# A change to a kernel

A Trainium2 kernel in raw Bass. Each change is traced through the code before it is run; then its result is given, and at the end why.

## The inputs

From the reference program:

~~~python
D_MODEL = 1024
BATCH = 1
SEQ = 256
DEPTH = 2
DEC_BATCH = 8
DEC_SEQ = 1
PAST_LEN = 2048
PAGE_SIZE = 128
HEAD_DIM = 64
D_A = 3 * D_MODEL // 8
D_B = D_MODEL // 4
D_C = D_MODEL - D_A - D_B
N_HEADS_B = D_B // HEAD_DIM
CONV_A = 3
CONV_C = 31
CHUNK = 128
D_IN = 3 * D_A + 2 * D_B + 2 * D_C
D_PLE = 256
D_FF = 11 * D_MODEL // 4
N_EXPERTS = 8
TOP_K = 2
D_EXPERT = 2 * D_MODEL
N_DENSE = (DEPTH + 1) // 2
N_MOE = DEPTH // 2
EPS = 1e-6
kernel_name = 'hybrid_conv_chunkmlp_conformer_decoder_step'
_drawn_inputs = setup_inputs
def setup_inputs(seed: int = 0) -> dict:
    key = jax.random.key(seed)
    ks = iter(jax.random.split(key, 40))
    f32 = jnp.float32
    def nrm(shape, scale):
        return jax.random.normal(next(ks), shape, f32) * scale
    def gain(shape):
        return 1.0 + nrm(shape, 0.05)
    return {
        'x_prompt': nrm((BATCH, SEQ, D_MODEL), 1.0),
        'x_sample': nrm((DEC_BATCH, DEC_SEQ, D_MODEL), 1.0),
        'state_conv_a': nrm((DEPTH, DEC_BATCH, CONV_A - 1, D_A), 1.0),
        'state_conv_c': nrm((DEPTH, DEC_BATCH, CONV_C - 1, D_C), 1.0),
        'p_prompt': nrm((DEPTH, BATCH, SEQ, D_PLE), 1.0),
        'p_sample': nrm((DEPTH, DEC_BATCH, DEC_SEQ, D_PLE), 1.0),
        'g_mix': gain((DEPTH, D_MODEL)),
        'w_in': nrm((DEPTH, D_MODEL, D_IN), D_MODEL ** -0.5),
        'w_conv_a': nrm((DEPTH, CONV_A, D_A), CONV_A ** -0.5),
        'w_s': nrm((DEPTH, N_HEADS_B, CHUNK, CHUNK), CHUNK ** -0.5),
        'b_s': 1.0 + nrm((DEPTH, N_HEADS_B, CHUNK), 0.1),
        'g_ln_b': gain((DEPTH, D_B)),
        'b_ln_b': nrm((DEPTH, D_B), 0.02),
        'w_conv_c': nrm((DEPTH, CONV_C, D_C), CONV_C ** -0.5),
        'b_conv_c': nrm((DEPTH, D_C), 0.02),
        'g_ln_c': gain((DEPTH, D_C)),
        'b_ln_c': nrm((DEPTH, D_C), 0.02),
        'g_out': gain((DEPTH, D_MODEL)),
        'w_o': nrm((DEPTH, D_MODEL, D_MODEL), D_MODEL ** -0.5),
        'g_ffn': gain((DEPTH, D_MODEL)),
        'w_ff_gate': nrm((N_DENSE, D_MODEL, D_FF), D_MODEL ** -0.5),
        'w_ff_up': nrm((N_DENSE, D_MODEL, D_FF), D_MODEL ** -0.5),
        'w_ff_down': nrm((N_DENSE, D_FF, D_MODEL), D_FF ** -0.5),
        'w_router': nrm((N_MOE, D_MODEL, N_EXPERTS), D_MODEL ** -0.5),
        'w_ex_gate': nrm((N_MOE, N_EXPERTS, D_MODEL, D_EXPERT), D_MODEL ** -0.5),
        'w_ex_up': nrm((N_MOE, N_EXPERTS, D_MODEL, D_EXPERT), D_MODEL ** -0.5),
        'w_ex_down': nrm((N_MOE, N_EXPERTS, D_EXPERT, D_MODEL), D_EXPERT ** -0.5),
        'g_ple': gain((DEPTH, D_MODEL)),
        'w_ple_gate': nrm((DEPTH, D_MODEL, D_MODEL), D_MODEL ** -0.5),
        'w_ple_proj': nrm((DEPTH, D_PLE, D_MODEL), D_PLE ** -0.5),
        'g_final': gain((D_MODEL,)),
    }
def setup_inputs(seed=0):
    import zlib
    import numpy as np
    out = dict(_drawn_inputs(seed))
    spreads = {}
    factors = {'b_ln_b': 2.878, 'b_ln_c': 2.879, 'g_ple': 5.619}
    for name, (base, spread) in spreads.items():
        noise = np.random.default_rng([zlib.crc32(name.encode()), seed]).standard_normal(out[name].shape)
        drawn = base * np.exp(spread * noise) if base else spread * noise
        out[name] = __import__('jax').numpy.asarray(drawn.astype(out[name].dtype))
    for name, factor in factors.items():
        out[name] = (out[name] * factor).astype(out[name].dtype)
    return out
~~~

## The kernel

This version passes the check below. Parts that the changes do not touch are left out, as marked.

~~~python
# ... lines 1 to 4 stand in the diff
F32R = mybir.dt.float32r
I32 = mybir.dt.int32
ALU = mybir.AluOpType
ACT = mybir.ActivationFunctionType
AX_X = mybir.AxisListType.X
P = 128
D_MODEL, SEQ, DEPTH, NB = 1024, 256, 2, 8
HEAD = 64
D_A, D_B = 3 * D_MODEL // 8, D_MODEL // 4
D_C = D_MODEL - D_A - D_B
TAPS_A, TAPS_C = 3, 31
D_PLE, D_FF, N_EXP, D_EXP = 256, 11 * D_MODEL // 4, 8, 2 * D_MODEL
EPS = 1e-6
T = SEQ + NB
KD = D_MODEL // P
CA, CB, CC = D_A // P, D_B // P, D_C // P
NHEAD = D_B // HEAD
CHUNKS = SEQ // P
KF, KE, KP = D_FF // P, D_EXP // P, D_PLE // P
TT = CHUNKS + 1
TOKS = [P] * CHUNKS + [NB]
CAP = 128
ROUNDS = -(-T // CAP)
UNITS = ROUNDS * N_EXP
WBLOCKS = 32
RING = 3
# ... lines 31 to 36 left out
SPLITS = 4
AHEAD = SPLITS - 1
# ... lines 39 to 43 left out
ONEHOT_Q = 3
INDEX_Q = 6
INDEXED_Q = 7
ROWS_Q = (28, DOWN_Q0 + 3)
# ... lines 48 to 53 stand in the diff
for _name, _n in (("g_mix", KD), ("g_ln_b", CB), ("b_ln_b", CB), ("b_conv_c", CC), ("g_ln_c", CC),
                  ("b_ln_c", CC), ("g_out", KD), ("g_ffn", KD), ("g_ple", KD), ("g_final", KD),
# ... lines 56 to 72 left out
BANKS = 4
# ... lines 74 to 86 left out
def dense_quarters(chunk):
    return min(NEED[chunk] + AHEAD, DENSE_Q)
def tail_quarters(k):
# ... lines 90 to 96 stand in the diff
        def sem(name):
            return ctx.enter_context(nc.semaphore(name))
        ring = sb("ring", [P, RING, WBLOCKS * P])
        whi = sb("whi", [P, SPLITS, QBLOCKS * P], F32R)
        wlo = sb("wlo", [P, SPLITS, QBLOCKS * P], F32R)
        gh_hi, gh_lo = (sb(f"gh_{x}", [P, KD, T], F32R) for x in ("hi", "lo"))
        hid_hi, hid_lo = (sb(f"hid_{x}", [P, KH, T], F32R) for x in ("hi", "lo"))
        p_hi, p_lo = (sb(f"p_{x}", [P, KP, T], F32R) for x in ("hi", "lo"))
        xg_hi, xg_lo = (g[:, :, :].rearrange("p c t -> p (c t)")[:, 0:KD * CAP].rearrange("p (c t) -> p c t", t=CAP)
                        for g in (gh_hi, gh_lo))
# ... lines 107 to 109 left out
        sq = sb("sq", [P, KD, T])
        pp = sb("pp", [P, KD, T])
        work = sb("work", [P, (KD + 2 * CB) * T])
# ... lines 113 to 123 left out
        rstd2 = sb("rstd2", [P, T])
# ... lines 125 to 127 left out
        ones = {d: sb(f"ones_{d}", [P, P]) for d in (D_MODEL, D_A, D_B, 1)}
        before = sb("before", [P, P])
        ident = sb("ident", [P, P])
        eps = sb("eps", [P, 1])
        iota = sb("iota", [P, CAP])
# ... lines 133 to 138 left out
        ntok = work[:, 0:TT * ROW].rearrange("p (j d) -> p j d", d=ROW)
        sq_row = sq[:, :, :].rearrange("p c t -> p (c t)")
        g_rows = [t[:, i, :] for t in (pe_in, sig, up, lnb) for i in range(2)]
        onehot = cv[:, :, :].rearrange("p c t -> p (c t)")[:, 0:TT * CAP].rearrange("p (j t) -> p j t", t=CAP)
# ... lines 143 to 151 stand in the diff
        htok = [up[:, :, :].rearrange("p b t -> p (b t)")[:, 0:512], vtok[:, :, :].rearrange("p b t -> p (b t)")]
        _s = [0]
        def cut(*shape):
            n = 1
            for k in shape:
                n *= k
            v = small[:, _s[0]:_s[0] + n]
            _s[0] += n
            return v if len(shape) == 1 else v.rearrange(
                "p (a b) -> p a b", b=shape[1]) if len(shape) == 2 else v.rearrange(
                "p (a b c) -> p a b c", b=shape[1], c=shape[2])
# ... lines 163 to 166 left out
        first = cut(TT, N_EXP)
        second = cut(TT, N_EXP)
        tmp8 = cut(TT, N_EXP)
        gate = cut(TT, N_EXP)
        top = cut(5, TT)
        place = cut(TT, UNITS + 1)
        member = cut(TT, UNITS + 1)
# ... lines 174 to 187 stand in the diff
            o = PAR[name][0] + i
            return par[:, l, o:o + 1]
# ... lines 190 to 192 left out
        consts = sem("consts_ready")
        loaded = [sem(f"layer_inputs_loaded_{l}") for l in range(DEPTH)]
        par_loaded = [sem(f"parameters_loaded_{l}") for l in range(DEPTH)]
        x_loaded = sem("x_loaded")
        landed = [sem(f"slot_landed_{i}") for i in range(RING)]
        tail_landed = sem("second_tail_slot_landed")
        dense = {n: sem(f"{n}_dense") for n in ("hi", "lo", "used")}
        tail = {n: sem(f"{n}_tail") for n in ("hi", "lo", "used")}
        acc_ready = sem("acc_ready")
        acc_evac = sem("acc_evacuated")
        dve_step = sem("dve_step")
        stored = sem("stored")
        flag_ready = sem("flag_ready")
        diag_ready = sem("diag_ready")
        diag_used = sem("diag_used")
        conv_0 = sem("first_chunk_convolved")
        L = [{n: sem(f"{n}_{l}") for n in (
            "gh_mix", "sq_mix", "ms", "root", "sigmoid_zc", "glu", "gelu", "taps",
            "mean", "centred", "squared", "variance", "root_v", "scaled", "ln_b", "vt", "vtok", "mixed",
            "y_c", "y_a", "y_b", "ys_sq", "y_ms", "y_root", "y_normed", "yn_hi", "yn", "sq_ffn",
            "gh_ple", "sq_ple", "sig_ple", "tails", "w_sT", "p_lo")} for l in range(DEPTH)]
# ... lines 214 to 223 stand in the diff
        block = ctx.enter_context(nc.Block())
        @block.sync
        def _(sp):
# ... lines 227 to 286 left out
        def _(pool):
# ... lines 288 to 294 stand in the diff
            pool.memset(apad[:, :, 0:TAPS_A - 1], 0.0).then_inc(consts, 1)
# ... lines 296 to 304 stand in the diff
            pool.affine_select(out=ident[:, :], in_=ident[:, :], compare_op=ALU.not_equal, fill=1.0,
                               base=0, pattern=[[-1, P]], channel_multiplier=1).then_inc(consts, 1)
            pool.affine_select(out=before[:, :], in_=before[:, :], compare_op=ALU.is_gt, fill=0.0,
                               base=0, pattern=[[1, P]], channel_multiplier=-1).then_inc(consts, 1)
            pool.affine_select(out=lt8[:, :, :], in_=lt8[:, :, :], compare_op=ALU.is_gt, fill=0.0,
                               base=0, pattern=[[1, N_EXP], [-1, N_EXP]], channel_multiplier=0).then_inc(consts, 1)
            for l in range(DEPTH):
# ... lines 312 to 331 left out
                pool.nop().then_inc(S["tails"], 1)
# ... lines 333 to 338 stand in the diff
                                        in_offset=bass.IndirectOffsetOnAxis(ap=slot_tok[:, 0:1], axis=0)).then_inc(
                                            M["rows_landed"], 16)
            def move_rows(first, end):
                with pool.Fori(first, end) as u:
                    pool.wait_ge(M["slot_tok"], u + 1)
                    pool.wait_ge(M["rows_turned"], 2 * u + 2)
# ... lines 345 to 373 stand in the diff
            pool.wait_ge(stored, 16 * (5 * DEPTH + 2))
# ... lines 375 to 396 left out
        def rank_and_gather(pe):
# ... lines 398 to 412 left out
            for half in range(2):
                for c in range(4):
                    k = half * 4 + c
                    for j in range(TT):
                        mm = pe.matmul(bank[XG_BANK[half]][:, c * CAP:(c + 1) * CAP], ntok[:, j, k * P:(k + 1) * P],
                                       onehot[:, j, :], start=(j == 0), stop=(j == TT - 1))
                mm.then_inc(M["rows_turned"], 1)
# ... lines 420 to 425 stand in the diff
                for c in range(4):
                    k = half * 4 + c
# ... lines 428 to 437 stand in the diff
                    pe.wait_ge(S["hexp_lo"], NG * u + n)
                pe.wait_ge(S["htok"], NG * u + (n + 1))
                for i in range(4):
# ... lines 441 to 447 stand in the diff
                    if q < 4 and q % 2 == 0:
                        pe.wait_ge(S["xg_lo"], 2 * u + (q // 2 + 1))
                    elif q < DOWN_Q0 and r == 0:
# ... lines 451 to 457 left out
                    for i in range(2):
# ... lines 459 to 466 left out
                        if i == 0:
                            mm.then_inc(S["used"], 1)
                        pe.matmul(out[:, :], xh, wlo[:, pos, cols_], start=False, stop=False)
                        mm = pe.matmul(out[:, :], xl, whi[:, pos, cols_], start=False, stop=(k == last))
                        if k == last:
# ... lines 472 to 481 stand in the diff
                        turn_rows(half)
        @block.tensor
        def _(pe):
# ... lines 485 to 491 stand in the diff
                        pe.wait_ge(acc_evac, c - BANKS + 1)
                    out = bank[c % BANKS][:, 0:T]
                    for k in range(len(hi)):
                        q, w = divmod(at[0], QBLOCKS)
                        if w == 0:
                            pe.wait_ge(S["lo"], q + 1)
                        if i == 0 and waits:
                            pe.wait_ge(waits, k + 1)
                        wh, wl = block_of(S, q, w)
                        mm = pe.matmul(out, wh, hi[k], start=(k == 0), stop=False)
                        if w == 0:
                            mm.then_inc(S["used"], 1)
# ... lines 504 to 510 stand in the diff
                for k, s in enumerate(srcs):
                    if waits:
                        pe.wait_ge(waits[0], waits[1] + k)
                    mm = pe.matmul(out[:, 0:T], ones[d][:, :], s, start=(k == 0), stop=(k == len(srcs) - 1))
                mm.then_inc(signal, 1)
# ... lines 516 to 520 left out
            for l in range(DEPTH):
# ... lines 522 to 581 left out
                if l == 0:
                    hids = both(hid_hi, hid_lo, KH)
                    project(B["ff"], KF, *ghs, S["gh_ffn"])
                    project(B["down"], KD, *hids, S["hid"])
                    project(B["ff2"], KF, *ghs)
# ... lines 587 to 615 stand in the diff
                if q % QUARTERS == 0:
                    act.wait_ge(landed[s % RING], u * (16 * UNIT_SLOTS // RING) + 16 * (s // RING + 1 + PRE_MOE // RING))
                act.wait_ge(S["used"], UNIT_Q * u + (q + 2))
                nc.scalar.activation(whi[:, q % SPLITS, :], quarter_at(q), ACT.Copy).then_inc(S["hi"], 1)
            def gathered_high(half):
                return nc.scalar.activation(xg_hi[:, half * 4:half * 4 + 4, :].rearrange("p c t -> p (c t)"),
                                            bank[XG_BANK[half]][:, :], ACT.Copy)
            if first == 0:
# ... lines 624 to 630 stand in the diff
                    if r == 2 and 1 <= n <= NG:
                        act.wait_ge(S["turned"], NG * u + n)
                        nc.scalar.activation(hexp_hi[:, 4 * n - 4:4 * n, :].rearrange("p c t -> p (c t)"),
                                             bank[4][:, :], ACT.Copy).then_inc(S["hexp_hi"], 1)
                    high(u, q + AHEAD)
                    if q < 2:
                        result_rows(act, u, q)
                    if q == 2:
# ... lines 639 to 655 stand in the diff
        def last_rows(act, units):
            for half in range(2):
                result_rows(act, units, half)
        @block.scalar
        def _(act):
# ... lines 661 to 697 left out
            for l in range(DEPTH):
# ... lines 699 to 794 left out
                else:
                    for j in range(CHUNKS):
                        token_rows(j, 1, 6 + j)
                    for half in range(2):
                        token_rows(CHUNKS, half, half)
                    root_of(bank[4], root[:, :], (S["ms"], 2), S["root"])
# ... lines 801 to 827 stand in the diff
                made = L[l + 1]["gh_mix"] if l + 1 < DEPTH else S["y_fin_h"]
# ... lines 829 to 841 left out
        def one_hot(u):
            for j in range(TT):
                n = TOKS[j]
                i = nc.vector.tensor_scalar(onehot[0:n, j, :], iota[0:n, :], place[0:n, j, bass.ds(u, 1)],
                                            member[0:n, j, bass.ds(u, 1)], ALU.is_equal, ALU.mult)
                if j == TT - 1:
                    i.then_inc(M["onehot"], 1)
        def route_tokens(dve, link, S):
# ... lines 850 to 870 left out
            def members(r):
                n = min(N_EXP, UNITS + 1 - r * N_EXP)
                return v.tensor_tensor(member[:, :, r * N_EXP:r * N_EXP + n], first[:, :, 0:n], second[:, :, 0:n], ALU.add)
            def places(r):
                n = min(N_EXP, UNITS + 1 - r * N_EXP)
                return v.tensor_scalar(place[:, :, r * N_EXP:r * N_EXP + n], ranks[:, :, 0:n], float(r * CAP), None,
                                       ALU.subtract)
# ... lines 878 to 888 left out
            dve.wait_ge(F["ntok"], 2 * TT)
# ... lines 890 to 892 left out
            dve.wait_ge(F["row_scales"], 1)
# ... lines 894 to 924 stand in the diff
                v.tensor_tensor(wlo[:, q % SPLITS, :], quarter_at(q), whi[:, q % SPLITS, :].bitcast(F32),
                                ALU.subtract).then_inc(S["lo"], 1)
            def gathered_low(half):
                c = slice(half * 4, half * 4 + 4)
                v.tensor_tensor(xg_lo[:, c, :].rearrange("p c t -> p (c t)"), bank[XG_BANK[half]][:, :],
                                xg_hi[:, c, :].rearrange("p c t -> p (c t)").bitcast(F32),
                                ALU.subtract).then_inc(S["xg_lo"], 1)
            if first == 0:
                for i in range(SPLITS):
                    dve.nop().then_inc(S["used"], 1)
                for i in range(2):
                    dve.nop().then_inc(S["down"], 1)
                for half in range(2):
# ... lines 938 to 945 stand in the diff
                        dve.wait_ge(S["up"], NG * u + n)
                        dve.wait_ge(S["silu"], NG * u + n)
                        v.tensor_tensor(htok[(n - 1) % 2], sg, bank[2 * ((n - 1) % 2) + 1][:, :],
                                        ALU.mult).then_inc(S["htok"], 1)
                    elif r == 2 and 1 <= n <= NG:
                        c = slice(4 * n - 4, 4 * n)
                        dve.wait_ge(S["hexp_hi"], NG * u + n)
                        v.tensor_tensor(hexp_lo[:, c, :].rearrange("p c t -> p (c t)"), bank[4][:, :],
                                        hexp_hi[:, c, :].rearrange("p c t -> p (c t)").bitcast(F32),
# ... lines 955 to 964 stand in the diff
        @block.vector
        def _(dve):
            steps = [0]
            def link(ins):
                steps[0] += 1
                ins.then_inc(dve_step, 1)
                dve.wait_ge(dve_step, steps[0])
# ... lines 972 to 983 left out
            def gain(l, name, k, signal, hi=gh_hi, lo=gh_lo):
                link(nc.vector.tensor_scalar(hi[:, k, :], h[:, k, :], col(l, name, k), None, ALU.mult))
                nc.vector.scalar_tensor_tensor(lo[:, k, :], h[:, k, :], col(l, name, k), hi[:, k, :].bitcast(F32),
                                               ALU.mult, ALU.subtract).then_inc(signal, 1)
# ... lines 988 to 1006 left out
            for l in range(DEPTH):
# ... lines 1008 to 1184 left out
                if l == 0:
# ... lines 1186 to 1190 left out
                    for half, (ff, down) in enumerate((("ff", "down"), ("ff2", "down2"))):
# ... lines 1192 to 1208 left out
                        for k in range(KD):
                            add_to_h(B[down] + k, k)
                            if half:
                                gain(l, "g_ple", k, S["gh_ple"])
# ... lines 1213 to 1239 stand in the diff
                        dve.wait_ge(S["sig_ple"], k - 1)
# ... lines 1241 to 1343 left out
~~~

## The check

Each version is built for the chip and then run in the instruction-level simulator with its race detector on. The run must end, and the outputs must be finite and agree with the reference within bounds. A version can fail by a data race, a semaphore race, a deadlock, NaN or inf, wrong values, a read of memory that it has not written, or a refusal by the build. The simulator fills memory that was never written with NaN and refuses most reads of bytes that still belong to an earlier tile. The race detector takes semaphore waits and drains, with what follows from them, as order. Queue order serves between TensorE's matmuls and transposes, except in the row-tile case below; on another engine it does not order a compute instruction's write after an earlier compute instruction's read, whatever the distance. It also counts as data races, when nothing orders them, two engines on one PSUM bank and 32-partition quadrant, reads included; two matmuls from different row tiles of one tiling mode into one bank and quadrant; and two Pool instructions in which different Q7 cores both read or both write the same 16 partitions, the cores being counted from each operand's start partition. A wait on an engine's compute instruction covers its earlier compute instructions. Most reads of SBUF or PSUM bytes last written under another tensor's name are refused, padding included.

## Change 1, to the kernel above

~~~diff
--- before.py
+++ after.py
@@ -1,4 +1,4 @@
-from contextlib import ExitStack
+from contextlib import ExitStack, nullcontext
 import concourse.bass as bass
 from concourse import mybir
 F32 = mybir.dt.float32
@@ -48,6 +48,11 @@
 XG_Q = (DOWN_Q0 + 3, DOWN_Q0 + 6)
 XG_BANK = (5, 1)
 ROW = D_MODEL + 1
+LAST = N_EXP - 1
+IDS_Q = 1
+SPREAD_Q = 8
+EARLY_Q = (36, 42)
+LAST_BANKS = (2, 4, 3, 5, 6, 7, 0, 1)
 assert UNIT_SLOTS % RING == 0 and PRE_MOE % RING == 0 and UNIT_Q % SPLITS == 0 and KF % 2 == 0
 PAR = {}
 _at = 0
@@ -90,7 +95,7 @@
     return min(k + 1 + AHEAD, TAIL_SLOTS * QUARTERS)
 def build(nc, wstream, x_in, p_in, par_in, state_in, y_out, a_prompt, a_sample, c_prompt, c_sample, v_sample):
     xn_rows = nc.dram_tensor("xn_rows", [T, ROW], F32, kind="Internal").ap()
-    y_rows = nc.dram_tensor("y_rows", [UNITS * CAP, D_MODEL], F32, kind="Internal").ap()
+    y_rows = nc.dram_tensor("y_rows", [1 + UNITS * CAP, D_MODEL], F32, kind="Internal").ap()
     with ExitStack() as ctx:
         def sb(name, shape, dt=F32):
             return ctx.enter_context(nc.sbuf_tensor(name, shape, dt))
@@ -143,9 +148,8 @@
         x_rows = sq_row[:, 0:ROW]
         logit_t = rstd2[0:N_EXP, :]
         y_tok = work[:, 0:D_MODEL]
-        y_pair = [[work[:, (1 + j) * D_MODEL:(2 + j) * D_MODEL] if i == 0 and j < CHUNKS else
-                   ring[:, RING - 1, (j if i else TT) * D_MODEL:(j + 1 if i else TT + 1) * D_MODEL]
-                   for j in range(TT)] for i in range(2)]
+        y_sum = [work[:, (1 + j) * D_MODEL:(2 + j) * D_MODEL] for j in range(CHUNKS)] + [sq_row[:, 0:D_MODEL]]
+        spread = rstd2[:, :]
         diag = sq_row[:, 2 * T:2 * T + DIAGS * P].rearrange("p (i q) -> p i q", q=P)
         assert 2 * T + DIAGS * P <= KD * T
         sg = sig[:, :, :].rearrange("p b t -> p (b t)")[:, 0:512]
@@ -174,14 +178,16 @@
         row_of = cut(TT, N_EXP)
         later = cut(TT, N_EXP)
         row = cut(2, TT)
-        tok_id = cut(TT)
+        slot_info = cut(TT, UNITS + 1, 2)
         first_row = cut(N_EXP)
         most = cut(1)
         warm = cut(2)
         flag = sb("flag", [1, 1], I32)
         slot_tok = sb("slot_tok", [P, 1], I32)
-        row_scale = sb("row_scale", [P, 1])
-        row_id = sb("row_id", [P, 2, TT], I32)
+        scales = sb("scales", [P, 2])
+        row_scale, out_scale = scales[:, 0:1], scales[:, 1:2]
+        slot_gate = sb("slot_gate", [P, 1])
+        row_id, late_id = (sb(n, [P, 2, TT], I32) for n in ("row_id", "late_id"))
         assert _s[0] <= 1024
         bank = [ctx.enter_context(nc.psum_tensor(f"bank{i}", [P, 512], F32)) for i in range(8)]
         def col(l, name, i=0):
@@ -214,10 +220,10 @@
         L[0].update({n: sem(n) for n in ("gh_ffn", "silu", "hid_f32", "hid_hi", "hid", "hid2")})
         L[1].update({n: sem(n) for n in ("y_fin_sq", "y_fin_h")})
         F = {n: sem(n) for n in ("ms_fin", "root_fin", "y_fin", "normed", "turned", "ntok", "logits",
-                                 "exp_in", "exp_out", "member", "ranks", "xn_stored", "row_ids", "weights",
+                                 "exp_in", "exp_out", "member", "ranks", "xn_stored", "row_ids",
                                  "cleared", "logits_t", "logits_copied", "roots_turned", "row_scales", "first_scales")}
-        pair_landed = [sem(f"pair_landed_{j}") for j in range(TT)]
-        F.update({n: sem(n) for n in ("pair_scaled", "pair_summed", "sums_turned")})
+        pair_landed = sem("pair_rows_landed")
+        F.update({n: sem(n) for n in ("early_turned", "early_added", "spread", "last_y", "sums_turned", "h_added", "hi_ple")})
         M = {n: sem(f"{n}_moe") for n in (
             "hi", "lo", "used", "onehot", "indexed", "slot_tok", "rows_landed", "rows_turned", "xg_hi", "xg_lo",
             "gate", "up", "silu", "htok", "turned", "hexp_hi", "hexp_lo", "down", "y_tok", "y_stored", "y_free", "moves", "first_scale", "row_scale")}
@@ -288,7 +294,7 @@
             for d, t in ones.items():
                 pool.memset(t[:, :], 1.0 / d).then_inc(consts, 1)
             pool.memset(eps[:, :], EPS).then_inc(consts, 1)
-            pool.memset(row_scale[:, :], 1.0).then_inc(consts, 1)
+            pool.memset(scales[:, :], 1.0).then_inc(consts, 1)
             pool.memset(ident[:, :], 0.0).then_inc(consts, 1)
             pool.memset(before[:, :], 1.0).then_inc(consts, 1)
             pool.memset(lt8[:, :, :], 1.0).then_inc(consts, 1)
@@ -296,9 +302,9 @@
             pool.memset(cpad[:, :, 0:TAPS_C - 1], 0.0).then_inc(consts, 1)
             pool.iota(iota[:, :], [[1, CAP]], base=0, channel_multiplier=0,
                       allow_small_or_imprecise_dtypes=True).then_inc(consts, 1)
-            pool.iota(tok_id, [[P, TT]], base=0, channel_multiplier=1,
+            pool.iota(slot_info[:, :, :, 0], [[P, TT], [0, UNITS + 1]], base=0, channel_multiplier=1,
                       allow_small_or_imprecise_dtypes=True).then_inc(consts, 1)
-            pool.iota(first_row, [[CAP, N_EXP]], base=0, channel_multiplier=0,
+            pool.iota(first_row, [[CAP, N_EXP]], base=1, channel_multiplier=0,
                       allow_small_or_imprecise_dtypes=True).then_inc(consts, 1)
             n = len(ones) + 10
             pool.wait_ge(consts, n)
@@ -333,6 +339,8 @@
             pool.wait_ge(L[1]["yn"], KD)
             pool.memset(onehot[:, TT - 1, :], 0.0).then_inc(F["cleared"], 1)
             pool.memset(ntok[:, TT - 1, :], 0.0).then_inc(F["cleared"], 1)
+            pool.wait_ge(F["cleared"], 2)
+            pool.dma_start(y_rows[0:1, :], ntok[P - 1:P, TT - 1, 0:D_MODEL]).then_inc(pair_landed, 16)
             def gather_rows():
                 pool.nop().then_inc(M["moves"], 1)
                 pool.indirect_dma_start(out=x_rows, out_offset=None, in_=xn_rows,
@@ -345,29 +353,40 @@
                     gather_rows()
                     pool.wait_ge(M["y_tok"], 2 * u + 4)
                     pool.nop().then_inc(M["moves"], 1)
-                    pool.dma_start(y_rows[bass.ds(u * CAP, CAP), :], y_tok).then_inc(M["y_stored"], 16)
+                    pool.dma_start(y_rows[bass.ds(u * CAP + 1, CAP), :], y_tok).then_inc(M["y_stored"], 16)
                     pool.wait_ge(M["y_stored"], 16 * u + 16)
                     pool.nop().then_inc(M["y_free"], 1)
             pool.wait_ge(F["xn_stored"], 16 * TT)
             for i in range(2):
                 pool.nop().then_inc(M["y_free"], 1)
-            move_rows(0, N_EXP)
+            move_rows(0, LAST)
+            def sum_rows(ids, units, landed_before):
+                for i in range(2):
+                    if i:
+                        pool.wait_ge(pair_landed, landed_before + 16 * TT)
+                    for j in range(TT):
+                        pool.indirect_dma_start(out=y_sum[j][0:TOKS[j], :], out_offset=None,
+                                                in_=y_rows[0:1 + units * CAP, :],
+                                                in_offset=bass.IndirectOffsetOnAxis(ap=ids[0:TOKS[j], i, j:j + 1], axis=0),
+                                                compute_op=ALU.add if i else ALU.bypass).then_inc(pair_landed, 16)
+            pool.wait_ge(pair_landed, 16)
+            pool.wait_ge(F["row_ids"], 1)
+            pool.wait_ge(M["rows_turned"], 2 * N_EXP)
+            sum_rows(row_id, LAST, 16)
             pool.wait_ge(flag_ready, 1)
             some = pool.value_load(flag[0:1, 0:1], min_val=0, max_val=1)
-            def gather_pairs(units):
-                for j in range(TT):
-                    for i in range(2):
-                        pool.indirect_dma_start(out=y_pair[i][j][0:TOKS[j], :], out_offset=None,
-                                                in_=y_rows[0:units * CAP, :],
-                                                in_offset=bass.IndirectOffsetOnAxis(
-                                                    ap=row_id[0:TOKS[j], i, j:j + 1], axis=0)).then_inc(
-                                                        pair_landed[j], 16)
-            pool.wait_ge(F["row_ids"], 1)
             with pool.If(some > 0):
+                pool.wait_ge(F["last_y"], 2)
+                pool.dma_start(y_rows[1 + LAST * CAP:1 + N_EXP * CAP, :], y_tok).then_inc(M["y_stored"], 16)
+                pool.wait_ge(M["y_stored"], 16 * N_EXP)
+                pool.nop().then_inc(M["y_free"], 1)
+                pool.wait_ge(M["slot_tok"], N_EXP)
+                pool.wait_ge(F["early_added"], KD + 1)
+                gather_rows()
                 move_rows(N_EXP, UNITS)
-                gather_pairs(UNITS)
-            with pool.If(some < 1):
-                gather_pairs(N_EXP)
+                pool.wait_ge(F["row_ids"], 2)
+                pool.wait_ge(M["rows_turned"], 2 * UNITS + 2)
+                sum_rows(late_id, UNITS, 32 * TT + 16)
             for c in range(0, KD, 4):
                 pool.wait_ge(F["y_fin"], c + 4)
                 pool.dma_start(y_out[:, c:c + 4, :], ycat[:, c:c + 4, :]).then_inc(stored, 16)
@@ -420,6 +439,9 @@
             pe.wait_ge(F["row_scales"], 1)
             for j in range(TT):
                 mm = pe.matmul(bank[4][:, 0:1], onehot[:, j, :], ntok[:, j, D_MODEL:ROW], start=(j == 0), stop=(j == TT - 1))
+            pe.wait_ge(flag_ready, 1)
+            for j in range(TT):
+                mm = pe.matmul(bank[4][:, 1:2], onehot[:, j, :], slot_info[:, j, 0, 1:2], start=(j == 0), stop=(j == TT - 1))
             mm.then_inc(F["first_scales"], 1)
         def experts(pe, S, first, end):
             def turn_rows(half):
@@ -428,10 +450,10 @@
                     mm = pe.transpose(bank[XG_BANK[half]][:, c * CAP:(c + 1) * CAP], x_rows[:, k * P:(k + 1) * P],
                                       ident[:, :])
                 mm.then_inc(S["rows_turned"], 1)
-            def index_slots():
+            def index_slots(u):
                 for j in range(TT):
-                    mm = pe.matmul(bank[5][:, 0:1], onehot[:, j, :], tok_id[:, j:j + 1],
-                                   start=(j == 0), stop=(j == TT - 1))
+                    mm = pe.matmul(bank[5][:, 0:2], onehot[:, j, :], slot_info[:, j, bass.ds(u, 1), :].rearrange(
+                        "p u i -> p (u i)"), start=(j == 0), stop=(j == TT - 1))
                 mm.then_inc(S["indexed"], 1)
             def turn(n, u):
                 if n:
@@ -441,7 +463,30 @@
                     mm = pe.transpose(bank[4][:, i * P:(i + 1) * P], htok[n % 2][:, i * P:(i + 1) * P],
                                       ident[:, :])
                 mm.then_inc(S["turned"], 1)
-            with pe.Fori(first, end) as u:
+            def spread_onehot():
+                for j in range(TT):
+                    n = TOKS[j]
+                    mm = pe.transpose(bank[5][:, j * P:j * P + n], onehot[0:n, j, :], ident[0:n, 0:n])
+                mm.then_inc(F["early_turned"], 1)
+            def turn_sums(half):
+                if half:
+                    pe.wait_ge(F["early_added"], 4)
+                pe.wait_ge(pair_landed, 32 * TT + 16)
+                for j in range(TT):
+                    for b in range(4):
+                        k = 4 * half + b
+                        mm = pe.transpose(bank[b][:, j * P:j * P + TOKS[j]], y_sum[j][0:TOKS[j], k * P:(k + 1) * P],
+                                          ident[0:TOKS[j], 0:TOKS[j]])
+                        if j == TT - 1:
+                            mm.then_inc(F["early_turned"], 1)
+            last_unit = first == LAST
+            if first == N_EXP:
+                pe.wait_ge(S["onehot"], N_EXP + 1)
+                index_slots(N_EXP)
+                pe.wait_ge(S["rows_landed"], 16 * N_EXP)
+                for half in range(2):
+                    turn_rows(half)
+            with nullcontext(first) if last_unit else pe.Fori(first, end) as u:
                 for q in range(UNIT_Q):
                     pos = q % SPLITS
                     n, r = divmod(q, GROUP_Q)
@@ -472,10 +517,14 @@
                             mm.then_inc(S["down"] if q >= DOWN_Q0 else S["up"] if r // 4 else S["gate"], 1)
                     if q >= GROUP_Q and r == 1 and n <= NG:
                         turn(n - 1, u)
-                    if q == INDEX_Q:
+                    if last_unit and q == SPREAD_Q:
+                        spread_onehot()
+                    if last_unit and q in EARLY_Q:
+                        turn_sums(EARLY_Q.index(q))
+                    if q == INDEX_Q and not last_unit:
                         pe.wait_ge(S["onehot"], u + 2)
-                        index_slots()
-                    if q in ROWS_Q:
+                        index_slots(u + 1)
+                    if q in ROWS_Q and not last_unit:
                         half = ROWS_Q.index(q)
                         if half == 0:
                             pe.wait_ge(S["rows_landed"], 16 * u + 16)
@@ -485,7 +534,7 @@
             at = [0]
             def block_of(S, q, w):
                 return (whi[:, q % SPLITS, w * P:(w + 1) * P], wlo[:, q % SPLITS, w * P:(w + 1) * P])
-            def project(first_chunk, n_chunks, hi, lo, waits=None, S=dense, between=None):
+            def project(first_chunk, n_chunks, hi, lo, waits=None, S=dense, between=None, after=None):
                 for i in range(n_chunks):
                     c = first_chunk + i
                     if c >= BANKS:
@@ -504,7 +553,10 @@
                         pe.matmul(out, wh, lo[k], start=False, stop=False)
                         mm = pe.matmul(out, wl, hi[k], start=False, stop=(k == len(hi) - 1))
                         at[0] += 1
-                    mm.then_inc(acc_ready, 1)
+                        if k == len(hi) - 1:
+                            mm.then_inc(acc_ready, 1)
+                        if after:
+                            after(k)
                     if between:
                         between()
             def average(out, d, srcs, signal, waits=None):
@@ -587,29 +639,47 @@
                     project(B["down2"], KD, *hids, S["hid2"])
                 else:
                     rank_and_gather(pe)
-                    experts(pe, M, 0, N_EXP)
+                    experts(pe, M, 0, LAST)
+                    experts(pe, M, LAST, N_EXP)
+                    pe.wait_ge(F["spread"], 1)
+                    pe.wait_ge(F["early_added"], KD)
+                    for k in range(KD):
+                        pe.wait_ge(F["last_y"], k // 4 + 1)
+                        pe.matmul(bank[LAST_BANKS[k]][:, 0:T], y_tok[:, k * P:(k + 1) * P], spread, start=True,
+                                  stop=True).then_inc(F["sums_turned"], 1)
                     pe.wait_ge(flag_ready, 1)
                     some = pe.value_load(flag[0:1, 0:1], min_val=0, max_val=1)
                     with pe.If(some > 0):
                         experts(pe, M, N_EXP, UNITS)
+                        pe.wait_ge(pair_landed, 64 * TT + 16)
+                        for j in range(TT):
+                            for k in range(KD):
+                                mm = pe.transpose(bank[LAST_BANKS[k]][:, j * P:j * P + TOKS[j]],
+                                                  y_sum[j][0:TOKS[j], k * P:(k + 1) * P], ident[0:TOKS[j], 0:TOKS[j]])
+                                if j == TT - 1:
+                                    mm.then_inc(F["sums_turned"], 1)
                     at[0] = 0
-                    for j in range(TT):
-                        pe.wait_ge(F["pair_summed"], j + 1)
-                        for k in range(KD):
-                            mm = pe.transpose(bank[(k + 4) % KD][:, j * P:j * P + TOKS[j]],
-                                              y_pair[0][j][0:TOKS[j], k * P:(k + 1) * P], ident[0:TOKS[j], 0:TOKS[j]])
-                            if j == TT - 1:
-                                mm.then_inc(F["sums_turned"], 1)
-                average(bank[4], D_MODEL, [sq[:, k, :] for k in range(KD)], S["ms"], (S["sq_ple"], 1))
-                project(B["ple"], KD, *ghs, S["gh_ple"], tail if l else dense)
+                if l == 0:
+                    average(bank[4], D_MODEL, [sq[:, k, :] for k in range(KD)], S["ms"], (S["sq_ple"], 1))
+                    project(B["ple"], KD, *ghs, S["gh_ple"])
+                else:
+                    def square_mean(k):
+                        pe.wait_ge(S["sq_ple"], k + 1)
+                        mm = pe.matmul(bank[4][:, 0:T], ones[D_MODEL][:, :], sq[:, k, :], start=(k == 0), stop=(k == KD - 1))
+                        if k == KD - 1:
+                            mm.then_inc(S["ms"], 1)
+                    assert LAST_BANKS[0] == B["ple"] % BANKS and LAST_BANKS[1] == 4
+                    project(B["ple"], 1, *ghs, S["gh_ple"], tail, after=lambda k: k and square_mean(k - 1))
+                    square_mean(KD - 1)
+                    project(B["ple"] + 1, KD - 1, *ghs, S=tail)
             average(bank[4], D_MODEL, [sq[:, k, :] for k in range(KD)], F["ms_fin"], (L[1]["y_fin_sq"], 1))
         def quarter_at(q):
             return ring[:, q // QUARTERS % RING, q % QUARTERS * (QBLOCKS * P):(q % QUARTERS + 1) * (QBLOCKS * P)]
-        def result_rows(act, u, half):
+        def result_rows(act, u, half, y_ready=M["y_tok"]):
             act.wait_ge(M["down"], 2 * u + (half + 1))
             act.wait_ge(M["y_free"], u + 1)
             nc.scalar.activation(y_tok[:, half * 512:(half + 1) * 512], bank[6 + half][:, :],
-                                 ACT.Copy, scale=row_scale[:, 0:1]).then_inc(M["y_tok"], 1)
+                                 ACT.Copy, scale=out_scale).then_inc(y_ready, 1)
         def expert_functions(act, S, first, end):
             def high(u, q):
                 s = q // QUARTERS
@@ -624,7 +694,14 @@
                 for half in range(2):
                     act.wait_ge(S["rows_turned"], half + 1)
                     gathered_high(half).then_inc(S["xg_hi"], 1)
-            with act.Fori(first, end) as u:
+            last_unit = first == LAST
+            if first == N_EXP:
+                act.wait_ge(M["y_free"], N_EXP + 2)
+                act.wait_ge(F["early_added"], KD + 1)
+                for half in range(2):
+                    act.wait_ge(S["rows_turned"], 2 * N_EXP + half + 1)
+                    gathered_high(half).then_inc(S["xg_hi"], 1)
+            with nullcontext(first) if last_unit else act.Fori(first, end) as u:
                 nc.scalar.activation(warm[:, 0:1], eps[:, :], ACT.Silu)
                 for q in range(UNIT_Q):
                     n, r = divmod(q, GROUP_Q)
@@ -639,17 +716,22 @@
                         act.wait_ge(S["y_tok"], 2 * u + 2)
                         if first == 0:
                             act.wait_ge(S["first_scale"], 1)
-                        nc.scalar.activation(row_scale[:, :], x_rows[:, D_MODEL:ROW], ACT.Copy).then_inc(S["row_scale"], 1)
+                        nc.scalar.activation(row_scale, x_rows[:, D_MODEL:ROW], ACT.Copy)
+                        nc.scalar.activation(out_scale, x_rows[:, D_MODEL:ROW], ACT.Copy, scale=slot_gate[:, 0:1]).then_inc(
+                            S["row_scale"], 1)
                     if r == 4 and n < NG:
                         act.wait_ge(S["gate"], NG * u + (n + 1))
                         if n == 0:
                             act.wait_ge(S["row_scale"], u + 1)
                         if n:
                             act.wait_ge(S["htok"], NG * u + n)
-                        nc.scalar.activation(sg, bank[2 * (n % 2)][:, :], ACT.Silu, scale=row_scale[:, 0:1]).then_inc(
+                        nc.scalar.activation(sg, bank[2 * (n % 2)][:, :], ACT.Silu, scale=row_scale).then_inc(
                             S["silu"], 1)
+                    if last_unit and q == SPREAD_Q + 2:
+                        act.wait_ge(F["early_turned"], 1)
+                        nc.scalar.activation(spread, bank[5][:, 0:T], ACT.Copy).then_inc(F["spread"], 1)
                     for half in range(2):
-                        if q == XG_Q[half]:
+                        if q == XG_Q[half] and not last_unit:
                             act.wait_ge(S["up"], NG * u + NG)
                             act.wait_ge(S["rows_turned"], 2 * u + (half + 3))
                             gathered_high(half).then_inc(S["xg_hi"], 1)
@@ -801,27 +883,24 @@
                     nc.scalar.activation(warm[:, 1:2], eps[:, :], ACT.Exp)
                     act.wait_ge(F["exp_in"], 1)
                     nc.scalar.activation(top[:, 3, :], top[:, 2, :], ACT.Exp).then_inc(F["exp_out"], 1)
-                    expert_functions(act, M, 0, N_EXP)
+                    expert_functions(act, M, 0, LAST)
+                    expert_functions(act, M, LAST, N_EXP)
                     act.wait_ge(M["hi"], N_EXP * UNIT_Q + AHEAD)
                     act.wait_ge(flag_ready, 1)
                     some = act.value_load(flag[0:1, 0:1], min_val=0, max_val=1)
+                    for half in range(2):
+                        result_rows(act, N_EXP, half, F["last_y"])
                     with act.If(some > 0):
                         expert_functions(act, M, N_EXP, UNITS)
                         act.wait_ge(M["hi"], UNITS * UNIT_Q + AHEAD)
                         last_rows(act, UNITS)
-                    with act.If(some < 1):
-                        last_rows(act, N_EXP)
                     for _ in range(AHEAD):
                         act.nop().then_inc(tail["hi"], 1)
                     done_hi[0] = AHEAD
-                    act.wait_ge(F["weights"], 1)
-                    for j in range(TT):
-                        act.wait_ge(pair_landed[j], 32)
-                        y = y_pair[0][j][0:TOKS[j], :]
-                        nc.scalar.activation(y, y, ACT.Copy, scale=top[0:TOKS[j], 0, j:j + 1]).then_inc(
-                            F["pair_scaled"], 1)
                     for k in range(KD):
-                        act.wait_ge(S["gh_ple"], k + 1)
+                        act.wait_ge(F["h_added"], k + 1)
+                        nc.scalar.activation(gh_hi[:, k, :], h[:, k, :], ACT.Copy, scale=col(l, "g_ple", k)).then_inc(
+                            F["hi_ple"], 1)
                         nc.scalar.activation(sq[:, k, :], h[:, k, :], ACT.Square).then_inc(S["sq_ple"], 1)
                 root_of(bank[4], root[:, :], (S["ms"], 3), S["root"])
                 done = L[l + 1]["sq_mix"] if l + 1 < DEPTH else S["y_fin_sq"]
@@ -894,31 +973,56 @@
             for n, j in ((P, slice(0, CHUNKS)), (NB, slice(CHUNKS, TT))):
                 i = v.tensor_tensor(top[0:n, 2, j], top[0:n, 2, j], ntok[0:n, j, D_MODEL], ALU.mult)
             i.then_inc(F["exp_in"], 1)
-            for r in range(1, ROUNDS + 1):
-                members(r)
-                places(r)
+            dve.wait_ge(F["exp_out"], 1)
+            link(v.tensor_scalar(top[:, 4, :], top[:, 3, :], 1.0, None, ALU.add))
+            link(v.reciprocal(top[:, 0, :], top[:, 4, :]))
+            v.tensor_tensor(tmp8, first, top[:, 0, :].unsqueeze(2).to_broadcast([P, TT, N_EXP]), ALU.mult)
+            link(v.tensor_tensor(top[:, 1, :], top[:, 3, :], top[:, 0, :], ALU.mult))
+            link(v.tensor_tensor(later, second, top[:, 1, :].unsqueeze(2).to_broadcast([P, TT, N_EXP]), ALU.mult))
+            v.tensor_tensor(slot_info[:, :, 0:N_EXP, 1], tmp8, later, ALU.add)
             link(v.tensor_reduce(most[0:1, :], bank[6][0:1, TT * N_EXP:(TT + 1) * N_EXP], AX_X, ALU.max))
             v.tensor_scalar(flag[0:1, 0:1], most[0:1, :], float(CAP), None, ALU.is_gt).then_inc(flag_ready, 1)
-            ranks = bank[6][:, 0:TT * N_EXP].rearrange("p (j e) -> p j e", e=N_EXP)
-            link(v.tensor_tensor(row_of, ranks, first_row.unsqueeze(1).to_broadcast([P, TT, N_EXP]), ALU.add))
-            for r in range(1, ROUNDS):
-                link(v.tensor_scalar(later, ranks, float(r * CAP), float((N_EXP - 1) * CAP), ALU.is_ge, ALU.mult))
-                link(v.tensor_tensor(row_of, row_of, later, ALU.add))
+        def chosen_rows(link, ids, signal):
+            v = nc.vector
             for i, chosen in enumerate((first, second)):
                 link(v.tensor_tensor(later, row_of, chosen, ALU.mult))
                 link(v.tensor_reduce(row[:, i, :], later, AX_X, ALU.add))
-            v.tensor_copy(row_id[:, :, :], row).then_inc(F["row_ids"], 1)
-        def token_weights(dve, link):
+            v.tensor_copy(ids[:, :, :], row).then_inc(signal, 1)
+        def early_rows(link):
             v = nc.vector
-            dve.wait_ge(F["exp_out"], 1)
-            link(v.tensor_scalar(top[:, 4, :], top[:, 3, :], 1.0, None, ALU.add))
-            link(v.reciprocal(top[:, 0, :], top[:, 4, :]))
-            i = v.tensor_tensor(top[:, 1, :], top[:, 3, :], top[:, 0, :], ALU.mult)
-            i.then_inc(F["weights"], 1)
-        def expert_rows(dve, S, first, end):
+            ranks = place[:, :, 0:N_EXP]
+            low = first_row.unsqueeze(1).to_broadcast([P, TT, N_EXP])
+            link(v.tensor_scalar(gate[:, 0, :], first_row, float(LAST * CAP), None, ALU.is_lt))
+            v.scalar_tensor_tensor(later, ranks, float(CAP), gate[:, 0, :].unsqueeze(1).to_broadcast([P, TT, N_EXP]),
+                                   ALU.is_lt, ALU.mult)
+            link(v.tensor_tensor(row_of, ranks, low, ALU.add))
+            link(v.tensor_tensor(row_of, row_of, later, ALU.mult))
+            chosen_rows(link, row_id, F["row_ids"])
+        def overflow_places(link):
+            v = nc.vector
+            ranks = place[:, :, 0:N_EXP]
+            for r in range(1, ROUNDS + 1):
+                c = slice(r * N_EXP, min((r + 1) * N_EXP, UNITS + 1))
+                n = c.stop - c.start
+                v.tensor_tensor(member[:, :, c], first[:, :, 0:n], second[:, :, 0:n], ALU.add)
+                v.tensor_scalar(place[:, :, c], ranks[:, :, 0:n], float(r * CAP), None, ALU.subtract)
+                i = v.tensor_copy(slot_info[:, :, c, 1], slot_info[:, :, 0:n, 1])
+            link(i)
+        def late_rows(link):
+            v = nc.vector
+            ranks = place[:, :, 0:N_EXP]
+            link(v.tensor_tensor(row_of, ranks, first_row.unsqueeze(1).to_broadcast([P, TT, N_EXP]), ALU.add))
+            for r in range(1, ROUNDS):
+                link(v.tensor_scalar(later, ranks, float(r * CAP), float(LAST * CAP), ALU.is_ge, ALU.mult))
+                link(v.tensor_tensor(row_of, row_of, later, ALU.add))
+            link(v.tensor_scalar(later, ranks, float(CAP), None, ALU.is_ge))
+            link(v.tensor_tensor(row_of, row_of, later, ALU.mult))
+            chosen_rows(link, late_id, F["row_ids"])
+        def expert_rows(dve, link, S, first, end):
             v = nc.vector
             def slots_indexed(u):
                 dve.wait_ge(S["indexed"], u)
+                v.tensor_copy(slot_gate[:, :], bank[5][:, 1:2])
                 v.tensor_copy(slot_tok[:, :], bank[5][:, 0:1]).then_inc(S["slot_tok"], 1)
             def low(u, q):
                 dve.wait_ge(S["hi"], UNIT_Q * u + (q + 1))
@@ -938,8 +1042,16 @@
                     dve.wait_ge(S["xg_hi"], half + 1)
                     gathered_low(half)
                 dve.wait_ge(F["first_scales"], 1)
+                v.tensor_copy(slot_gate[:, :], bank[4][:, 1:2])
                 v.tensor_copy(x_rows[:, D_MODEL:ROW], bank[4][:, 0:1]).then_inc(S["first_scale"], 1)
-            with dve.Fori(first, end) as u:
+            last_unit = first == LAST
+            if first == N_EXP:
+                one_hot(N_EXP)
+                slots_indexed(N_EXP)
+                for half in range(2):
+                    dve.wait_ge(S["xg_hi"], 2 * N_EXP + half + 1)
+                    gathered_low(half)
+            with nullcontext(first) if last_unit else dve.Fori(first, end) as u:
                 for q in range(UNIT_Q):
                     n, r = divmod(q, GROUP_Q)
                     if r == 0 and 1 <= n <= NG:
@@ -955,10 +1067,20 @@
                                         ALU.subtract).then_inc(S["hexp_lo"], 1)
                     low(u, q + AHEAD)
                     for half in range(2):
-                        if q == XG_Q[half]:
+                        if q == XG_Q[half] and not last_unit:
                             dve.wait_ge(S["xg_hi"], 2 * u + (half + 3))
                             gathered_low(half)
-                    if q == ONEHOT_Q:
+                    if last_unit:
+                        if q == IDS_Q:
+                            early_rows(link)
+                        for half in range(2):
+                            if q == EARLY_Q[half] + 2:
+                                for b in range(4):
+                                    k = half * 4 + b
+                                    dve.wait_ge(F["early_turned"], k + 2)
+                                    v.tensor_tensor(h[:, k, :], h[:, k, :], bank[b][:, 0:T], ALU.add).then_inc(
+                                        F["early_added"], 1)
+                    elif q == ONEHOT_Q:
                         one_hot(u + 1)
                     elif q == INDEXED_Q:
                         slots_indexed(u + 1)
@@ -1213,27 +1335,41 @@
                             low_upto(dense_quarters(B[down] + k))
                 else:
                     route_tokens(dve, link, S)
-                    expert_rows(dve, M, 0, N_EXP)
-                    token_weights(dve, link)
+                    expert_rows(dve, link, M, 0, LAST)
+                    expert_rows(dve, link, M, LAST, N_EXP)
                     dve.wait_ge(M["lo"], N_EXP * UNIT_Q + AHEAD)
                     dve.wait_ge(flag_ready, 1)
                     some = dve.value_load(flag[0:1, 0:1], min_val=0, max_val=1)
+                    dve.wait_ge(F["early_added"], KD)
+                    def sum_and_split(turned):
+                        for _ in range(AHEAD):
+                            dve.nop().then_inc(tail["lo"], 1)
+                        def split(k):
+                            dve.wait_ge(F["hi_ple"], k + 1)
+                            nc.vector.scalar_tensor_tensor(gh_lo[:, k, :], h[:, k, :], col(l, "g_ple", k),
+                                                           gh_hi[:, k, :].bitcast(F32), ALU.mult,
+                                                           ALU.subtract).then_inc(S["gh_ple"], 1)
+                        for k in range(KD):
+                            dve.wait_ge(F["sums_turned"], turned + k + 1)
+                            nc.vector.tensor_tensor(h[:, k, :], h[:, k, :], bank[LAST_BANKS[k]][:, 0:T],
+                                                    ALU.add).then_inc(F["h_added"], 1)
+                            if k:
+                                split(k - 1)
+                        split(KD - 1)
+                    with dve.If(some < 1):
+                        sum_and_split(0)
                     with dve.If(some > 0):
-                        expert_rows(dve, M, N_EXP, UNITS)
+                        for k in range(KD):
+                            dve.wait_ge(F["sums_turned"], k + 1)
+                            i = nc.vector.tensor_tensor(h[:, k, :], h[:, k, :], bank[LAST_BANKS[k]][:, 0:T], ALU.add)
+                        i.then_inc(F["early_added"], 1)
+                        dve.wait_ge(F["early_added"], KD + 1)
+                        overflow_places(link)
+                        late_rows(link)
+                        expert_rows(dve, link, M, N_EXP, UNITS)
                         dve.wait_ge(M["lo"], UNITS * UNIT_Q + AHEAD)
-                    for _ in range(AHEAD):
-                        dve.nop().then_inc(tail["lo"], 1)
+                        sum_and_split(KD)
                     done_lo[0] = AHEAD
-                    for j in range(TT):
-                        dve.wait_ge(pair_landed[j], 32)
-                        dve.wait_ge(F["pair_scaled"], j + 1)
-                        y, other = (y_pair[i][j][0:TOKS[j], :] for i in range(2))
-                        nc.vector.scalar_tensor_tensor(y, other, top[0:TOKS[j], 1, j:j + 1], y, ALU.mult,
-                                                       ALU.add).then_inc(F["pair_summed"], 1)
-                    for k in range(KD):
-                        dve.wait_ge(F["sums_turned"], k + 1)
-                        link(nc.vector.tensor_tensor(h[:, k, :], h[:, k, :], bank[(k + 4) % KD][:, 0:T], ALU.add))
-                        gain(l, "g_ple", k, S["gh_ple"])
                 reciprocal_root((S["root"], 3))
                 for k in range(KD):
                     if k >= 2:
~~~

### Trace

1. Hunks in order.
   - Imports `nullcontext`. Constants `LAST`=7, `IDS_Q`, `SPREAD_Q`, `EARLY_Q`, `LAST_BANKS`.
   - `y_rows` gains a row 0.
   - `y_pair` becomes `y_sum` (work 1024:3072 and sq_row 0:1024); `spread` = `rstd2`.
   - `tok_id` becomes `slot_info` [3, 25, 2]; adds `scales`, `slot_gate`, `late_id`.
   - Semaphores: `weights`, `pair_scaled`, `pair_summed` go; `pair_landed` becomes single; `early_turned`, `early_added`, `spread`, `last_y`, `h_added`, `hi_ple` are new.
   - Pool: iotas, zero-row DMA, `move_rows(0, LAST)`, `sum_rows` with accumulation, new overflow branch.
   - PE: gate column in bank 4, two-column `index_slots(u)`, `spread_onehot`, `turn_sums`, unrolled last unit, final matmuls through `spread`, interleaved `square_mean`.
   - ACT: `out_scale`, spread copy, `last_y`, `gh_hi` made here.
   - DVE: weights moved into `route_tokens`; `early_rows`, `overflow_places`, `late_rows`, `sum_and_split`, with `link` handed to `expert_rows`.

2. Gate values. `slot_info[:, :, 0:N_EXP, 1]` is written before `flag_ready` is incremented, and PE has `pe.wait_ge(flag_ready, 1)` before reading column 1. Could this wait cycle? DVE needs `exp_out`, which ACT gives after `exp_in`, before `expert_functions`; nothing printed there waits on `first_scales`. The second group in bank 4 has `start=True` in column 1; the Trainium skill's PSUM page says this clears bits and not data, and column 0 is already complete. Closed.

3. Indexing loop. At u=0 PE waits `onehot` 2 and indexes unit 1; at u=3, 5 and unit 4; at u=6, 8 and unit 7. DVE has one initial `onehot` increment plus seven. `slot_gate` is written before the `slot_tok` increment, and reaches ACT through Pool's gather, `rows_landed` and `rows_turned`. Does DVE overwrite `slot_gate` at q=7 before ACT reads it at q=2? `low(u, 10)` waits for a `hi` that ACT issues at q=7, after its read. Closed.

4. `out_scale` is written at q=2 after `act.wait_ge(S["y_tok"], 2 * u + 2)`, which covers the reads in `result_rows`. The next read follows a `row_scale` wait in the same unit. The initial 1.0 comes from the memset of `scales`. Closed.

5. Pool's counts. `move_rows(0, 7)` at u=6 waits `y_tok` 16, reached at q=1 of unit 7, then `y_stored` 112. `y_free` ends at 2+7=9, which the final `result_rows(act, 8, ...)` needs. `down` is 2+16=18, and its waits are 17 and 18. These agree.

6. `sum_rows`. The zero-row DMA reads partition 127 of `ntok`, after `cleared` 2, and brings `pair_landed` to 16. Three gathers bring 64, the wait before the adds; three adds bring 112 = `32 * TT + 16`, PE's wait. Does `y_sum[2]` destroy `x_rows`? `rows_turned` 16 is waited, and ACT's later read is column 1024, outside 0:1024. The row ids: expert 6 begins at 769 < 896 and is kept; expert 7 at 897 becomes row 0. The largest id is 896 of 897 rows. Closed.

7. Last unit's banks. `spread_onehot` at q=8 writes bank 5; PE's `xg_lo` waits of 15 and 16 at q=0 and 2 cover its last readers. `turn_sums` at q=36 writes banks 0 to 3; the last gate/up reads are covered by the `htok` wait before `turn(3, u)`. Half 1 waits `early_added` 4. DVE's waits run 2..9; PE gives 1+8. DVE at q=38 has already supplied `low` for 41, so PE can reach q=36; q=42's weights come at DVE's q=39. No cycle.

8. Final matmuls. `early_added` 8 frees banks 0 to 3; `spread` frees bank 5; `last_y` 2 precedes k=4 and so frees banks 6 and 7. In the ple projection, `square_mean(0)` runs after `gh_ple` 2, hence after DVE's add from bank 4 at k=1. `gh_hi` is written by ACT after `h_added`, which follows PE's last use of the aliased `xg_hi`. Closed.

9. DVE's `link`. It is `steps[0] += 1`, `ins.then_inc(dve_step, 1)`, `dve.wait_ge(dve_step, steps[0])`. The threshold is a Python number fixed when the code is built; the increment happens only if the instruction runs. Is it ever called under a runtime condition? `early_rows(link)` is in the unrolled last unit: unconditional, fine. The `Fori` over units 0 to 6 calls no `link`. But `with dve.If(some > 0):` holds `overflow_places(link)` and `late_rows(link)`.

10. Count there. `ROUNDS` = ceil(264/128) = 3. `overflow_places`: one. `late_rows`: 1 + 2·2 + 2 = 7, where `chosen_rows` adds 4. That is 12 steps in all. The `some < 1` branch runs only `sum_and_split(0)`, which has no `link` and no `dve_step` increment. So if the branch is skipped with `steps[0]` = s before it, `dve_step` stands at s while the next `link` waits for at least s+13 and its own increment gives s+1.

11. Correction to the count: `late_rows` is 1 for the sum, 4 for the rounds, 2 for the `is_ge` and product, 4 in `chosen_rows`, so 11, and 12 with `overflow_places`. The 7 in step 10 left out the 4; the total stands.

12. Is the branch skipped? 264 tokens choose two of eight experts, about 66 per expert, against `CAP` 128. With random normal router weights and tokens a load above 128 is very unlikely, so `flag` is 0.

13. Is there a `link` afterwards? The removed loop had one in `link(nc.vector.tensor_tensor(h...` and more in `gain`; those are gone for this layer. Next is `reciprocal_root((S["root"], 3))`, whose body is left out, as is most of what follows it. Its DVE result is presumably read by later DVE instructions. The Trainium skill's VectorE page says that a DRAIN does not make a same-engine read after write safe; `dve_step` is the semaphore that the printed code uses for this. No printed line adds 12 to `dve_step` or lowers `steps` in the other branch. DVE would then wait for ever, and PE, ACT and Pool's output store behind it.

14. Remaining: SP's waits, possibly on `moves` (now 14 before overflow), are left out and not judged. The dynamic slice in `index_slots` merges a size-1 dimension, which is legal in form.

15. Weighing. On the path without overflow the data paths, banks and counts close. The fault is the twelve conditional `link` steps, met on every schedule when no expert overflows; the one unseen point is that DVE links again after the branch, which its dependencies make very likely. The forecast is a hang at the first such wait after the expert section.

Verdict before the run: it deadlocks (chance of passing: 11 in 100).

### Result

The version deadlocked.

~~~text
DeadlockException: Deadlock detected!
simulate(): machine quiescent with 41 timeline(s) still parked — deadlock:
  core 0 I-10483: parked on SemWait { wait: SyncWait { sync_type: semaphore, id: 118, ant_name: Some("dve_step"), wait_mode: sem_ge_imm, wait_value: Some(273), wait_reg: None }, receive_overhead_ns: 11 }
  core 0 I-10572: parked on SemWait { wait: SyncWait { sync_type: semaphore, id: 97, ant_name: Some("barrier_Pool_Activation_PE_DVE_SP_release"), wait_mode: sem_ge_imm, wait_value: Some(1), wait_reg: None }, receive_overhead_ns: 0 }
  core 0 I-6486: parked on SemWait { wait: SyncWait { sync_type: semaphore, id: 114, ant_name: Some("lo_tail"), wait_mode: sem_ge_imm, wait_value: Some(4), wait_reg: None }, receive_overhead_ns: 29 }
~~~

## Trying a fix

Steps 9 to 13 found it: DVE's parked wait for `dve_step` 273 includes the twelve `link` increments of the skipped overflow branch. The wait for `lo_tail` 4 likely starves behind it. The skipped path has to supply those increments, counted from `steps` after tracing the branch.

~~~diff
--- before.py
+++ after.py
@@ -1357,6 +1357,5 @@
                                 split(k - 1)
                         split(KD - 1)
-                    with dve.If(some < 1):
-                        sum_and_split(0)
+                    linked = steps[0]
                     with dve.If(some > 0):
                         for k in range(KD):
@@ -1370,4 +1369,8 @@
                         dve.wait_ge(M["lo"], UNITS * UNIT_Q + AHEAD)
                         sum_and_split(KD)
+                    with dve.If(some < 1):
+                        for _ in range(steps[0] - linked):
+                            dve.nop().then_inc(dve_step, 1)
+                        sum_and_split(0)
                     done_lo[0] = AHEAD
                 reciprocal_root((S["root"], 3))
~~~

Both branches now leave `dve_step` equal to `steps[0]`. The twelve nops follow the last link's wait and precede the next link, so each increment is ordered and no semaphore is added. Moving the `some < 1` branch last changes no runtime path. The risk is a second fault after the old stopping point: the final norm, the tail quarters or SP's left-out waits. The rest of the trace closed, so a pass is likely. Chance of passing: 80 in 100.

The patched version passed the check.

The pass confirms that the skipped path lacked `dve_step` increments. It cures the fault: the nops supply what the branch withholds, with no wait added and no overlap given up. They could as well follow `sum_and_split(0)`. The run took the skipped path, since only there do the patched lines add increments, so it says nothing of how the overflow branch runs. The starved `lo_tail` wait rested partly on left-out lines. The patched version was not run on a chip.

## Why change 1 failed

The rule comes from `link` itself: its threshold is a Python number built on every path, so each runtime path has to add the same increments before the next `link`. Before the change the branch held only `expert_rows(dve, M, N_EXP, UNITS)`, which took no `link`, and a wait on `M["lo"]`.

A chip would hang too (not run): the code's wait is unsatisfiable, which the Trainium skill's page on debugging hangs lists as a usual cause.

The trace in hindsight. Steps 9 to 11 decided it, and they hold on a recount, with step 11's 11 for `late_rows` in place of step 10's 7. Two later steps rested on something unprinted: step 12 guessed from the load of about 66 per expert that the branch is skipped, and step 13 said that the later result is "presumably read", with the body of `reciprocal_root` left out. The message shows that a later link exists and fits a skipped branch. The `moves` doubt in step 14 came to nothing: the patched version passed with those waits as they were, and no second fault showed.

To carry over. When a helper that counts semaphore steps in Python is handed into a runtime `If`, check that every path adds the same increments, or that the branch has its own semaphore and counter.
